# A change to a kernel

A Trainium2 kernel in raw Bass. Each change is traced through the code before it is run; then its result is given, and at the end why.

## The inputs

From the reference program:

~~~python
D_MODEL = 1024
BATCH = 1
SEQ = 512
DEPTH = 1
DEC_BATCH = 8
DEC_SEQ = 1
PAST_LEN = 512
PAGE_SIZE = 128
H_DIFF = 4
DH_DIFF = 64
H_DSA = 8
DH_DSA = 64
H_IDX = 8
DH_IDX = 64
TOPK_MAX = 256
N_GROUPS = 4
EXPERTS_PER_GROUP = 8
N_EXPERTS = N_GROUPS * EXPERTS_PER_GROUP
D_EXPERT = 512
TOP_K_EXPERTS = 2
ROPE_THETA = 10000.0
EPS = 1e-6
Q_BLOCK = 128
DSA_Q_BLOCK = 64
W_DIFF = H_DIFF * 2 * DH_DIFF
W_DSA = H_DSA * DH_DSA
W_IDX_Q = H_IDX * DH_IDX
SPLIT_SIZES = (W_DIFF, W_DIFF, W_DIFF, W_DSA, W_DSA, W_DSA, W_IDX_Q, DH_IDX, H_IDX, D_MODEL, D_MODEL)
P_TOTAL = 3 * W_DIFF + 3 * W_DSA + W_IDX_Q + DH_IDX + H_IDX + 2 * D_MODEL
kernel_name = 'diffattn_dsa_hiermoe_step'
~~~

The reference program's inputs, by name, type and shape:

~~~text
x_prompt: float32 [1, 512, 1024]
x_sample: float32 [8, 1, 1024]
cache_diff_k: float32 [1, 40, 128, 4, 2, 64]
cache_diff_v: float32 [1, 40, 128, 4, 128]
cache_dsa_k: float32 [1, 40, 128, 8, 64]
cache_dsa_v: float32 [1, 40, 128, 8, 64]
cache_idx_k: float32 [1, 40, 128, 64]
page_table: int32 [8, 4]
g_mix: float32 [1, 1024]
w_in: float32 [1, 1024, 5704]
g_q_diff: float32 [1, 64]
g_k_diff: float32 [1, 64]
lam_q1: float32 [1, 64]
lam_k1: float32 [1, 64]
lam_q2: float32 [1, 64]
lam_k2: float32 [1, 64]
g_subln: float32 [1, 128]
g_q_dsa: float32 [1, 64]
g_k_dsa: float32 [1, 64]
w_o_diff: float32 [1, 512, 1024]
w_o_dsa: float32 [1, 512, 1024]
w_out: float32 [1, 1024, 1024]
g_ffn: float32 [1, 1024]
w_group: float32 [1, 1024, 4]
w_router: float32 [1, 1024, 32]
w_gate: float32 [1, 32, 1024, 512]
w_up: float32 [1, 32, 1024, 512]
w_down: float32 [1, 32, 512, 1024]
~~~

## The kernel

This version passes the check below. Parts that the changes do not touch are left out, as marked.

~~~python
import concourse.bass as bass
from concourse import mybir
from contextlib import ExitStack
import numpy as np
F32, I32 = mybir.dt.float32, mybir.dt.int32
ALU = mybir.AluOpType
ACT = mybir.ActivationFunctionType
AX = mybir.AxisListType
D = 1024
KD = D // 128
SEQ, NS = 512, 8
NT = SEQ // 128
TILES = NT + 1
TOK = SEQ + NS
ROWS = [128] * NT + [NS]
H, DH = 8, 64
W = H * DH
NB = W // 128
PAGE, NPAGE = 128, 4
PAST = PAGE * NPAGE
# ... lines 21 to 37 left out
C_DH, C_DB, C_SB, C_END = 1070, 1074, 1082, 1086
# ... lines 39 to 58 left out
def rope_table():
    pos = np.full(128 * TILES, PAST, np.float32)
# ... lines 61 to 63 left out
    t = np.stack([np.cos(ang), np.cos(ang), np.sin(ang), np.sin(ang)], 1).astype(np.float32)
    return np.ascontiguousarray(t.reshape(TILES, 128, 2, DH).transpose(1, 2, 0, 3).reshape(128, -1))
class Chain:
    def __init__(self, eng, sem):
        self.eng, self.sem, self.n = eng, sem, 0
    def __call__(self, ins):
        self.n += 1
        ins.then_inc(self.sem, 1)
        self.eng.wait_ge(self.sem, self.n)
def bcast(ap, n, axis):
    shape = list(ap.shape)
    return ap.unsqueeze(axis).to_broadcast(shape[:axis] + [n] + shape[axis:])
ORDER = ["qi", "kw", "ks", "qs", "vs", "kd", "qd", "vd"]
UNITS = [(k, i) for k in ORDER for i in range(TILES)]
NORMED = ("ks", "qs", "kd", "qd")
TURNED = ("qi", "kw") + NORMED
STORED = ("kw", "ks", "kd", "vs", "vd")
WIDTH = {k: W for k in ORDER} | {"kw": DH + H}
NEXT_COLUMNS = [(OFF[k], WIDTH[k]) for k in ORDER] + [(OFF["gd"], W), (OFF["gd"] + W, W)]
def is_turned(unit):
# ... lines 84 to 89 stand in the diff
    for j in range(steps):
        for g in range(NB):
            last = nc.tensor.matmul(bank[32 * g:32 * g + NS, 0:128], xT[:, j, 0:NS], w[:, j, 128 * g:128 * g + 128],
                                    start=j == 0, stop=j == steps - 1)
    return last
def page_of(sp, s, b, n):
    if (b, n) in s.pages:
        return s.pages[b, n]
    return sp.value_load(s.ptab[0:1, NPAGE * b + n:NPAGE * b + n + 1], min_val=0, max_val=s.pool - 1)
def gather_rows(nc, s, n, rows):
    nc.gpsimd.indirect_dma_start(out=s.xg[n], out_offset=None, in_=s.rows[:, :],
                                 in_offset=bass.IndirectOffsetOnAxis(ap=rows, axis=0),
                                 bounds_check=TOK - 1, oob_is_err=False).then_inc(s.xg_in[n], 16)
def normalise_inputs(nc, io, s):
    with ExitStack() as ctx:
        sq = ctx.enter_context(nc.sbuf_tensor("n_sq", [128, D], F32))
        ms = ctx.enter_context(nc.sbuf_tensor("n_ms", [128, TILES], F32))
        rs = ctx.enter_context(nc.sbuf_tensor("n_rs", [128, TILES], F32))
        xn = ctx.enter_context(nc.sbuf_tensor("n_xn", [128, 2, D], F32))
        tp = ctx.enter_context(nc.psum_tensor("n_tp", [128, 2, 4, 128], F32))
        sem = lambda n: s.first_sems.append(nc.alloc_semaphore("n_" + n)) or s.first_sems[-1]
        x_in = [sem("x_first"), sem("x_rest")]
        consts_in, x_sq, x_scaled, turned, evicted, tables_in, scales = map(
            sem, ["consts_in", "x_sq", "x_scaled", "turned", "evicted", "tables_in", "scales"])
# ... lines 114 to 144 left out
        def _(dve):
            for i, p in enumerate(ROWS):
                dve.wait_ge(x_in[i > 0], 32 if i else 16)
                dve.wait_ge(scales, 2 * i + 2)
                if i >= 2:
                    dve.wait_ge(turned, 2 * (i - 1))
                nc.vector.tensor_scalar(xn[0:p, i % 2, :], s.x[0:p, i, :], rs[0:p, i:i + 1], None, ALU.mult).then_inc(x_scaled, 1)
                if i:
                    dve.wait_ge(tables_in, 80)
                    for e in range(2):
                        nc.vector.tensor_tensor(s.rg[:, i - 1, e], s.rope[:, e], bcast(s.gains[:, i - 1, :], TILES, 1), ALU.mult)
                for h in range(2):
                    dve.wait_ge(turned, 2 * i + h + 1)
                    nc.vector.tensor_tensor(s.xT[:, 4 * h:4 * h + 4, 128 * i:128 * i + p], tp[:, h, :, 0:p],
                                            bcast(s.gmix[:, 4 * h:4 * h + 4], p, 2), ALU.mult).then_inc(evicted, 1)
        @block.tensor
        def _(pe):
            pe.wait_ge(consts_in, 32)
            for i, p in enumerate(ROWS):
                pe.wait_ge(x_scaled, i + 1)
                for h in range(2):
                    if i:
                        pe.wait_ge(evicted, 2 * (i - 1) + h + 1)
                    for j in range(4):
                        last = nc.tensor.transpose(tp[:, h, j, 0:p], xn[0:p, i % 2, (4 * h + j) * 128:(4 * h + j + 1) * 128],
                                                   s.ident[0:p, 0:p])
                    last.then_inc(turned, 1)
IDX_FROM = 12
# ... lines 173 to 178 stand in the diff
    with ExitStack() as ctx:
        sb = lambda n, sh, dt=F32: ctx.enter_context(nc.sbuf_tensor("p_" + n, sh, dt))
        ps = lambda n, sh: ctx.enter_context(nc.psum_tensor("p_" + n, sh, F32))
        sem = lambda n: s.next_sems.append(nc.alloc_semaphore("p_" + n)) or s.next_sems[-1]
# ... lines 183 to 189 stand in the diff
        relu = sb("relu", [128, 2, W])
        m8 = sb("m8", [128, 8])
        score, score_s = [t for t in s.sel[1:]], s.sel_s
# ... lines 193 to 198 stand in the diff
        z = [ps(f"z{n}", [128, W]) for n in range(3)]
        tp = [ps(f"tp{n}", [128, W]) for n in range(2)]
        xs = [ps(f"xs{n}", [128, W]) for n in range(2)]
        ss = ps("ss", [64, PAST])
        (proj, z_free, squared, ms_ready, rs_ready, y_ready, turned, turn_out, pool_chain, chain, x_ready, x_free, relu_done, relu_used,
# ... lines 204 to 210 stand in the diff
        lsum, lexp = t0[:, 6 * DH:6 * DH + 2], t0[:, 6 * DH + 2:6 * DH + 4]
        nc.clear_and_free_semaphores(s.first_sems)
# ... lines 213 to 225 stand in the diff
            sp.dma_start(s.ptab[:], io["page_table"].rearrange("b n -> (b n)").unsqueeze(0)).then_inc(ptab_in, 16)
            for n, l in enumerate(("lam_q1", "lam_q2", "lam_k1", "lam_k2")):
                sp.dma_start(lams[:, n, :], io[l].to_broadcast([128, DH])).then_inc(lams_in, 16)
            sp.dma_start(s.gsub[:], io["g_subln"].rearrange("a p -> p a"), allow_slow_non_contiguous=True).then_inc(lams_in, 16)
            sp.wait_ge(ptab_in, 16)
            def index_pages(samples):
                for b in samples:
                    for n in range(NPAGE):
                        page = page_of(sp, s, b, n)
                        if n < KEPT_PAGES:
                            s.pages[b, n] = page
                        sp.dma_start(pages_i[:, n, b, :], io["cache_idx_k"][0, page]).then_inc(pages_in, 16)
            index_pages(range(NS // 2))
            for u, (k, i) in enumerate(UNITS):
                p = ROWS[i]
                if k in STORED:
                    sp.wait_ge(y_ready, u + 1)
                    dst = io["new_%s_%s" % (out_of[k], "p" if i < NT else "s")]
                    dst = dst[128 * i:128 * i + p] if i < NT else dst[:]
                    if k[0] == "v":
# ... lines 246 to 252 stand in the diff
                    sp.dma_start(s.queries[k[1]], s.row[k][:]).then_inc(q_stored, 16)
                if u == U - TILES + 1:
                    sp.wait_ge(q_stored, 32)
                    for b in range(2):
                        sp.dma_start(s.qB[:, b, :], s.queries["d"][b:b + 1, :].to_broadcast([128, W])).then_inc(s.qB_in[b], 16)
                    for n in range(KEY_PLACES):
                        page = page_of(sp, s, 0, n)
                        sp.dma_start(s.key_page[:, n, :], io["cache_diff_k"][0, page].rearrange("p h c d -> p (h c d)")).then_inc(s.key_in[n], 16)
                if i == NT:
                    sp.wait_ge(proj, u + 1)
                    off, n = NEXT_COLUMNS[c + 2]
                    sp.dma_start(s.w[:, c % 2, :, 0:n], io["w_in"][0][:, off:off + n]
# ... lines 265 to 279 stand in the diff
                if nt >= 2:
                    pe.wait_ge(turn_out, nt - 1)
# ... lines 282 to 291 stand in the diff
                nonlocal ne
                if 2 <= ne < PAIRS + 2:
                    pe.wait_ge(kTi_ready, ne - 1)
                elif ne >= PAIRS + 2:
# ... lines 296 to 302 stand in the diff
                    if i == 0:
                        pe.wait_ge(s.w_in[c % 2], 16 * (c // 2 + 1))
                    if u >= 3:
                        pe.wait_ge(z_free, u - 2)
                    if i == NT and k != "kw":
                        last = small_product(nc, z[u % 3], s.xT[:, :, SEQ:TOK], s.w[:, c % 2], KD)
                    else:
                        for j in range(KD):
# ... lines 311 to 317 stand in the diff
                    bank, r = take_bank(), 64 * (h % 2)
                    nc.tensor.matmul(bank[:, 0:128 * (t + 1)], qiT[r:r + 64, h // 2, 128 * t:128 * t + 128],
                                     kiT[r:r + 64, 0:128 * (t + 1)], start=True, stop=True).then_inc(x_ready, 1)
                if u == SAMPLE_AT:
                    pe.wait_ge(pages_in, 16 * NS * NPAGE)
                    pe.wait_ge(blk0, 3)
                    for step in range(PAIRS + 1):
                        if step < PAIRS:
                            bank = take_bank()
                            for n in range(NPAGE):
                                last = nc.tensor.transpose(bank[:, 128 * n:128 * n + 128],
                                                           pages_i[:, n, 2 * step:2 * step + 2, :].rearrange("p b d -> p (b d)"), s.ident[:])
                            last.then_inc(x_ready, 1)
                        if step == 0:
                            continue
                        b = step - 1
                        pe.wait_ge(kTi_ready, b + 1)
                        last = nc.tensor.matmul(ss[:], qblk[:, 64 * b:64 * b + 64], kTi[:, b % 2, :], start=b == 0, stop=b == PAIRS - 1)
                        last.then_inc(ss_ready, 1)
                    bank = take_bank()
                    pe.wait_ge(newk_ready, 2)
                    for b in range(PAIRS):
                        nc.tensor.matmul(bank[0:64, 0:1], qblk[:, 64 * b:64 * b + 64], newk[:, b:b + 1], start=b == 0, stop=b == PAIRS - 1)
                    pe.wait_ge(wi_ready, TILES)
                    nc.tensor.matmul(bank[0:64, 8:16], s.c[0:NS, C_E:C_ET], wi[0:NS, NT, :], start=True, stop=True).then_inc(x_ready, 1)
                if u == SAMPLE_AT + 1:
                    pe.wait_ge(samp, 3)
                    bank = take_bank()
                    nc.tensor.matmul(bank[0:NS, :], ew[:], relu_s[:, 0:PAST], start=True, stop=True).then_inc(x_ready, 1)
                    bank = take_bank()
                    nc.tensor.matmul(bank[0:NS, 0:1], ew[:], relu_s[:, PAST:PAST + 1], start=True, stop=True).then_inc(x_ready, 1)
# ... lines 349 to 355 stand in the diff
                if u < U and UNITS[u][1] == NT and UNITS[u][0] != "kw":
                    act.wait_ge(proj, u + 1)
                    if u >= TILES:
                        act.wait_ge(y_ready, u - TILES + 1)
                    for g in range(NB):
                        nc.scalar.copy(zs[:, 128 * g:128 * g + 128], z[u % 3][32 * g:32 * g + NS, 0:128]).then_inc(zs_ready, 1)
                    nz += NB
                    act.wait_ge(zs_ready, nz)
                if u < U and UNITS[u][0] in NORMED:
                    p = ROWS[UNITS[u][1]]
                    act.wait_ge(proj, u + 1)
                    if ns >= 2:
# ... lines 368 to 375 stand in the diff
                    bank = tp[nt % 2]
                    if k == "kw":
                        ins = nc.scalar.copy(kiT[:, 128 * i:128 * i + 128] if i < NT else kiTs[:], bank[:, 0:p])
                    elif k == "qi" and i == NT:
                        act.wait_ge(blk0, 1)
                        for r in range(2):
                            dst = qblk[64 * r:64 * r + 64].rearrange("d (b c) -> d b c", c=80)[:, :, 8 * r:8 * r + H]
                            nc.scalar.copy(dst, bank[0:DH, 0:NS * H].rearrange("d (h b r) -> d r b h", h=H, r=2)[:, r]).then_inc(blk0, 1)
                    else:
                        dst = (qiT if k == "qi" else s.T[k])[:, :, 128 * i:128 * i + p]
                        ins = nc.scalar.copy(dst, bank[:, 0:NB * p].rearrange("f (j t) -> f j t", j=NB))
                    if not (k == "qi" and i == NT):
                        ins.then_inc(turn_out, 1)
                    else:
                        act.wait_ge(blk0, 3)
                        act.sem_inc(turn_out, 1)
                    nt += 1
                for t, h in extras.get(u, ()):
                    act.wait_ge(x_ready, X_SAMPLE + nx + 1)
# ... lines 395 to 399 left out
                if u == SAMPLE_AT:
                    act.wait_ge(turn_out, turned_before(2 * TILES))
# ... lines 402 to 410 left out
                    nc.scalar.activation(relu_s[:, 0:PAST], ss[:], ACT.Relu, scale=DH ** -0.5).then_inc(samp, 1)
                    act.wait_ge(x_ready, PAIRS + 1)
                    nc.scalar.activation(relu_s[:, PAST:PAST + 1], xs[PAIRS % 2][0:64, 0:1], ACT.Relu, scale=DH ** -0.5).then_inc(samp, 1)
        @block.gpsimd
        def _(pool):
            n = 0
            nc.gpsimd.memset(qblk[:], 0.0).then_inc(blk0, 1)
            for u, (k, i) in enumerate(UNITS):
                if k in NORMED:
# ... lines 420 to 428 left out
        def _(dve):
            link = Chain(dve, chain)
            nm = nr = nx = 0
            nturn = 0
            heads = lambda ap: ap.rearrange("p (h d) -> p h d", h=H)
            def sums(u):
                nonlocal nm
                k, i = UNITS[u]
                if k in NORMED:
                    p = ROWS[i]
                    dve.wait_ge(squared, nm + 1)
                    if nm >= 2:
                        dve.wait_ge(rs_ready, nm - 1)
                    nc.vector.tensor_reduce(ms[0:p, nm % 2, :], heads(sq[0:p, nm % 2, :]), AX.X, ALU.add).then_inc(ms_ready, 1)
                    nm += 1
            def finish(u):
                nonlocal nr
                k, i = UNITS[u]
                p = ROWS[i]
                bank = z[u % 3]
                dve.wait_ge(proj, u + 1)
# ... lines 450 to 459 stand in the diff
                    dve.sem_inc(y_ready, 1)
                    return
                if k == "kw":
                    n, hh = DH, 1
                    src = bank[0:p, 0:DH].unsqueeze(1)
                    cos, sin = s.rope[0:p, 0, i, :], s.rope[0:p, 1, i, :]
                elif k == "qi":
                    n, hh = W, H
                    src = heads(bank[0:p, :])
                    cos, sin = s.rope[0:p, 0, i, :], s.rope[0:p, 1, i, :]
                else:
                    n, hh = W, H
                    g = ("ks", "qs", "kd", "qd").index(k)
                    cos, sin = s.rg[0:p, g, 0, i, :], s.rg[0:p, g, 1, i, :]
                    dve.wait_ge(rs_ready, nr + 1)
                    nc.vector.tensor_tensor(heads(t0[0:p, :]), heads(bank[0:p, :]), bcast(rs[0:p, nr % 2, :], DH, 2), ALU.mult).then_inc(z_free, 1)
                    dve.wait_ge(z_free, u + 1)
                    nr += 1
# ... lines 478 to 484 stand in the diff
                last = nc.vector.tensor_tensor(vb, src, bcast(sin, hh, 1), ALU.mult)
                if k in NORMED:
                    link(last)
                else:
                    last.then_inc(z_free, 1)
                    dve.wait_ge(z_free, u + 1)
                hd = DH // 2
# ... lines 492 to 500 stand in the diff
                link(nc.vector.max(m8[0:buf.shape[0], :], buf))
                link(nc.vector.match_replace(buf, m8[0:buf.shape[0], :], buf, TAKEN))
            def masks():
                while rounds:
                    take8(rounds.pop(0))
                for t in range(1, NT):
                    nc.vector.tensor_scalar(score[t - 1][:], score[t - 1][:], TAKEN, MASKED, ALU.not_equal, ALU.mult)
                nc.vector.tensor_scalar(score_s[:], score_s[:], TAKEN, MASKED, ALU.not_equal, ALU.mult)
            for u in range(U):
                k, i = UNITS[u]
                if u == 2:
                    dve.wait_ge(lams_in, 80)
                    link(nc.vector.tensor_tensor(lprod, lams[:, 0:2, :], lams[:, 2:4, :], ALU.mult))
                    nc.vector.tensor_reduce(lsum, lprod, AX.X, ALU.add).then_inc(lam_sum, 1)
                if u == 4:
                    dve.wait_ge(lam_exp, 1)
                    link(nc.vector.tensor_tensor(s.neglam[:], lexp[:, 1:2], lexp[:, 0:1], ALU.subtract))
# ... lines 518 to 525 stand in the diff
                    if nx == 0:
                        dve.wait_ge(wi_ready, TILES)
                    dve.wait_ge(relu_done, nx + 1)
                    acc = score[t - 1]
                    ins = nc.vector.scalar_tensor_tensor(acc[:], relu[:, nx % 2, 0:n], wi[:, t, h:h + 1],
                                                         s.c[:, C_E - n:C_E] if h == 0 else acc[:], ALU.mult, ALU.add)
                    ins.then_inc(relu_used, 1)
                    dve.wait_ge(relu_used, nx + 1)
                    dve.sem_inc(x_free, 1)
                    nx += 1
                    if h == H - 1:
                        rounds += [score[t - 1][:]] * TK_ROUNDS
                if u == SAMPLE_AT:
                    dve.wait_ge(x_ready, PAIRS + 1)
                    dve.wait_ge(samp, 2)
                    link(nc.vector.tensor_tensor(wtmp[:], xs[PAIRS % 2][0:64, 8:16], s.c[0:64, C_HM:C_IOTA], ALU.mult))
                    link(nc.vector.tensor_reduce(wcol[:], wtmp[:], AX.X, ALU.add))
                    link(nc.vector.tensor_scalar(ew[:], s.c[0:64, C_ET:C_HM], wcol[:], None, ALU.mult))
                    dve.sem_inc(samp, 1)
                    dve.sem_inc(x_free, 1)
                if u == SAMPLE_AT + 1:
                    dve.wait_ge(x_ready, PAIRS + 2)
                    link(nc.vector.tensor_copy(score_s[:, 0:PAST], xs[(PAIRS + 1) % 2][0:NS, :]))
                    dve.sem_inc(x_free, 1)
                    dve.wait_ge(x_ready, PAIRS + 3)
                    link(nc.vector.tensor_copy(score_s[:, PAST:PAST + 1], xs[PAIRS % 2][0:NS, 0:1]))
                    dve.sem_inc(x_free, 1)
                    rounds += [score_s[:]] * TK_ROUNDS
# ... lines 554 to 560 stand in the diff
JOB_OF = {n: next(q for q, j in enumerate(JOBS) if j[3] >= n) for n in range(len(A_UNITS))}
LAG = 3
STEPS = len(A_UNITS) + LAG + 1
PASSES = [(k, c) for k in range(2) for c in range(2)]
GATES = [(q, i) for q in range(len(PASSES)) for i in range(TILES)]
GATE_PARTS = [(u, j) for u, (q, i) in enumerate(GATES) for j in range(KD if i < NT else 1)]
GATE_FROM, GATE_RATE = 1, 2
def gate_parts(step):
    first = GATE_RATE * (step - GATE_FROM)
    return GATE_PARTS[max(first, 0):max(first + GATE_RATE, 0)] if step < STEPS else GATE_PARTS[GATE_RATE * (STEPS - GATE_FROM):]
GATE_DONE = [next(n for n in range(STEPS + 1) if (u, KD - 1 if i < NT else 0) in gate_parts(n)) for u, (q, i) in enumerate(GATES)]
SQUARES_OF_TILE = [max(n for n, (t, kind, h) in enumerate(A_UNITS) if (t, kind) == (tile, "d")) for tile in range(NT)]
KEYS = [(k, b, n) for k in "ds" for b in range(NS) for n in range(NPAGE)]
KEY_FROM, KEY_PLACES = 3, 4
CACHE = dict(kd="cache_diff_k", ks="cache_dsa_k", vd="cache_diff_v", vs="cache_dsa_v")
def attend_prompt(nc, io, s):
    UN, JN = len(A_UNITS), len(JOBS)
    with ExitStack() as ctx:
        sb = lambda n, sh, dt=F32: ctx.enter_context(nc.sbuf_tensor("a_" + n, sh, dt))
        ps = lambda n, sh: ctx.enter_context(nc.psum_tensor("a_" + n, sh, F32))
        sem = lambda n: ctx.enter_context(nc.semaphore("a_" + n))
# ... lines 582 to 588 left out
        T = [ps(f"T{n}", [128, W]) for n in range(2)]
        O = [ps(f"O{n}", [128, W]) for n in range(2)]
        G = [ps(f"G{n}", [128, W]) for n in range(2)]
        (chain, scored, max_ready, p_ready, combined, turned, copied, pv_done, o_sq, o_ms, o_rs,
         pool_chain, o_ready, o_turned, o_done, gate_made, gate_out, k_used, k_summed, inv_ready, p_scaled, s_out) = map(sem, (
             "chain scored max_ready p_ready combined turned copied pv_done o_sq o_ms o_rs "
             "pool_chain o_ready o_turned o_done gate_made gate_out k_used k_summed inv_ready p_scaled s_out").split())
        O_d, O_s = O
        w_more = [sem(f"w_more{n}") for n in range(2)]
        logit_stored = [sem(f"logit_stored{n}") for n in range(2)]
# ... lines 599 to 605 left out
        turns = []
        for q in range(JN):
            turns += [("job", q)] + [("out", t) for t in range(NT) if last_job[t, "d"] == q - 3]
        bank_of = {use: T[x % 2] for x, use in enumerate(turns)}
# ... lines 610 to 631 left out
        def _(pe):
            used = 0
            def take_turn():
                nonlocal used
                if used >= 2:
                    what, x = turns[used - 2]
# ... lines 638 to 642 left out
            def turn(q):
                t, kind, h, n = JOBS[q]
                if kind == "d":
                    pe.wait_ge(combined, pairs_before(n + 1))
                    src = mix[:, (pairs_before(n + 1) - 1) % 2, :]
                else:
                    pe.wait_ge(p_scaled, singles_before(n + 1))
                    src = prob[:, n % 4, :]
                take_turn()
                for b in range(t + 1):
                    last = nc.tensor.transpose(bank_of["job", q][:, 128 * b:128 * b + 128], src[:, 128 * b:128 * b + 128], s.ident[:])
                last.then_inc(turned, 1)
# ... lines 655 to 674 left out
            def turn_output(t):
                pe.wait_ge(o_ready, t + 1)
                take_turn()
                for j in range(NB):
                    last = nc.tensor.transpose(bank_of["out", t][:, 128 * j:128 * j + 128], on[:, 128 * j:128 * j + 128], s.ident[:])
# ... lines 680 to 695 left out
            for n in range(STEPS):
# ... lines 697 to 705 left out
                while q < jobs_upto(n):
                    turn(q)
# ... lines 708 to 715 left out
        def _(act):
            q = 0
            pieces = 0
            def copy(q):
                t = JOBS[q][0]
                act.wait_ge(turned, q + 1)
# ... lines 722 to 747 left out
            for n in range(STEPS):
                if n < UN:
                    t, kind, h = A_UNITS[n]
                    act.wait_ge(max_ready, n + 1)
                    if n >= 4:
                        if A_UNITS[n - 4][1] == "d":
                            act.wait_ge(combined, pairs_before(n - 3) + (A_UNITS[n - 4][2] % 2 == 0))
                        else:
                            act.wait_ge(turned, JOB_OF[n - 4] + 1)
# ... lines 757 to 794 left out
        def _(dve):
            link = Chain(dve, chain)
            def combine(n):
# ... lines 798 to 800 left out
                if m > 2:
                    q2 = [q for q, j in enumerate(JOBS) if j[1] == "d"][m - 3]
                    dve.wait_ge(turned, q2 + 1)
# ... lines 804 to 819 left out
            def output_turned(t):
                dve.wait_ge(o_turned, t + 1)
                nc.vector.tensor_scalar(s.oT["d"][:, :, 128 * t:128 * t + 128], bank_of["out", t][:].rearrange("p (j q) -> p j q", j=NB),
                                        s.gsub[:], None, ALU.mult).then_inc(o_done, 1)
            def output_s(t):
                dve.wait_ge(pv_done, last_job[t, "s"] + 1)
                nc.vector.tensor_copy(s.oT["s"][:, :, 128 * t:128 * t + 128], O_s[:].rearrange("p (j q) -> p j q", j=NB)).then_inc(s_out, 1)
# ... lines 827 to 862 left out
RING = 3
# ... lines 864 to 879 left out
def merge(nc, io, s):
    R = NS * H
    with ExitStack() as ctx:
        sb = lambda n, sh, dt=F32: ctx.enter_context(nc.sbuf_tensor("g_" + n, sh, dt))
        ps = lambda n, sh: ctx.enter_context(nc.psum_tensor("g_" + n, sh, F32))
        sem = lambda n: ctx.enter_context(nc.semaphore("g_" + n))
# ... lines 886 to 894 left out
        sc, pr, selb = (scp[0:R, 516 * n:516 * n + PAST + 1] for n in range(3))
# ... lines 896 to 920 left out
        (made, g_exp, gs_exp, y_read, chain, merged_ready, turned, mt_out, summed, x_done, x_in, sel_up, sel_read, nk_ready, nk_up,
         nk_read, sc_ready, max_ready, p_ready, weights, p_turned, a_ready, v_used, o_ready, ov_ready, ext_ready,
         oq_ready, o_sum, orr_ready, o_rs, oT_ready, ms_ready, zeros_ready) = map(sem, (
             "made g_exp gs_exp y_read chain merged_ready turned mt_out summed x_done x_in sel_up sel_read nk_ready nk_up "
             "nk_read sc_ready max_ready p_ready weights p_turned a_ready v_used o_ready ov_ready ext_ready "
             "oq_ready o_sum orr_ready o_rs oT_ready ms_ready zeros_ready").split())
        (wr_in, wr_ready, x_sq, pool_chain, rms, hn_ready, h_turned, hT_out, logits, differ, decided, weighed, ranked, tab_in, shares_in, tabled,
         table_ready) = map(sem, ("wr_in wr_ready x_sq pool_chain rms hn_ready h_turned hT_out logits differ decided weighed ranked tab_in "
                                  "shares_in tabled table_ready").split())
        w_out_in = [sem(f"w_out_in{n}") for n in range(2)]
        gate_in = [sem(f"gate_in{n}") for n in range(2)]
        page_in = [sem(f"page_in{n}") for n in range(PLACES)]
# ... lines 933 to 936 left out
        def _(sp):
# ... lines 938 to 952 left out
            sp.wait_ge(turned, 2 * TILES)
# ... lines 954 to 984 left out
        def _(pe):
            def product(m):
# ... lines 987 to 990 left out
                bank = ring[m % RING]
# ... lines 992 to 994 left out
                x = s.oT["ds"[k]]
                if i == NT:
                    last = small_product(nc, bank, x[:, :, SEQ:TOK], w, NB)
                else:
                    for j in range(NB):
                        last = nc.tensor.matmul(bank[:], x[:, j, 128 * i:128 * i + 128], w[:, j, :], start=j == 0, stop=j == NB - 1)
                last.then_inc(made, 1)
            def turn(i):
                p = ROWS[i]
                src = merged[:, i] if i < NT else merged_s[:]
                for h in range(2):
                    if i == NT:
                        pe.wait_ge(ms_ready, 1)
                    else:
                        pe.wait_ge(merged_ready, 2 * i + h + 1)
                    if order(i):
                        pe.wait_ge(mt_out, half(i, h) - 2)
                    for j in range(4):
                        last = nc.tensor.transpose(B[h][:, 128 * j:128 * j + p], src[:, 128 * (4 * h + j):128 * (4 * h + j) + 128],
                                                   s.ident[0:p, 0:p])
                    last.then_inc(turned, 1)
# ... lines 1016 to 1031 left out
            def values(c, b):
# ... lines 1033 to 1044 left out
                if b % group == group - 1:
                    nc.tensor.matmul(acc[0:32, :], aN[k][:, 32 * (b // group):32 * (b // group) + 32], s.row["v" + k], start=False,
                                     stop=True, skip_group_check=True).then_inc(o_ready, 1)
            def extract(n):
# ... lines 1049 to 1051 left out
                dst, e, w = ((S0[:, 0:32], C_DB, NS), (S0[:, 128:144], C_SB, 4), (O[:, 0:16], C_SB, 4))[n]
                for j in range(NB):
                    last = nc.tensor.matmul(dst[:, w * j:w * j + w], prod[:, 128 * j:128 * j + 128], s.c[:, e:e + w], start=True, stop=True)
                last.then_inc(ext_ready, 1)
            def norm(i, h):
# ... lines 1057 to 1062 left out
                for j in range(4):
                    last = nc.tensor.transpose(ring[h][:, 128 * j:128 * j + p], s.x[0:p, i, 128 * (4 * h + j):128 * (4 * h + j) + 128],
                                               s.ident[0:p, 0:p])
# ... lines 1066 to 1078 left out
            def rank(i):
                a, p = order(i), ROWS[i]
                pe.wait_ge(decided, a + 1)
                dst = ring[2][0:p, 128 + 32 * (a % 2):160 + 32 * (a % 2)]
                last = nc.tensor.matmul(dst, s.c[0:p, C_LT:C_LT + p], C[0:p, :], start=True, stop=a == 0, skip_group_check=True)
                if a:
                    last = nc.tensor.matmul(dst, s.c[:, C_ONE:C_ONE + p], s.Cpre[:], start=False, stop=True, skip_group_check=True)
# ... lines 1086 to 1103 left out
            nc.tensor.matmul(P[0:R, :], s.c[0:NS, C_E:C_ET], s.sel_s[:, 0:PAST], start=True, stop=True)
            nc.tensor.matmul(O[0:R, 0:1], s.c[0:NS, C_E:C_ET], s.sel_s[:, PAST:PAST + 1], start=True, stop=True).then_inc(sel_up, 1)
            m = 0
            for sl in range(SLOTS_A):
                if sl == SLOTS_A - 1:
                    turn(0)
# ... lines 1110 to 1131 left out
                if sl in SOFTMAX_AT:
                    k = SOFTMAX_AT[sl]
                    for n in range(NPAGE):
                        last = nc.tensor.transpose(P[0:R, 128 * n:128 * n + 128], sT[k][:, n, :], s.ident[:])
                    last.then_inc(sc_ready, 1)
                if sl - 1 in SOFTMAX_AT:
                    i = "ds".index(SOFTMAX_AT[sl - 1])
                    pe.wait_ge(weights, 2 * i + 2)
                    for n in range(NPAGE):
                        nc.tensor.transpose(P[:, 64 * n:64 * n + R], pr[:, 128 * n:128 * n + 128], s.ident[0:R, 0:R])
                    nc.tensor.matmul(P[0:NS, 256:256 + R], s.c[0:R, C_ET:C_HM], dg[:], start=True, stop=True).then_inc(p_turned, 1)
            turn(1)
# ... lines 1144 to 1152 left out
            turn(NT)
# ... lines 1154 to 1160 left out
            turn(2)
# ... lines 1162 to 1169 left out
            turn(3)
# ... lines 1171 to 1181 left out
        def _(act):
# ... lines 1183 to 1190 left out
            def copy(i):
                p = ROWS[i]
                x = mT[order(i) % 2]
                for h in range(2):
                    act.wait_ge(turned, half(i, h))
# ... lines 1196 to 1274 left out
        def _(dve):
# ... lines 1276 to 1278 left out
            def merge_tile(m):
# ... lines 1280 to 1286 left out
                dst = merged[:, i, W * c:W * c + W]
                v.tensor_tensor(branch[:] if k else dst, ring[m % RING][:], g, ALU.mult).then_inc(y_read, 1)
                if k:
                    dve.wait_ge(y_read, m + 1)
                    v.tensor_tensor(dst, dst, branch[:], ALU.add).then_inc(merged_ready, 1)
# ... lines 1292 to 1302 left out
            def largest(k):
                i = "ds".index(k)
                dve.wait_ge(sc_ready, i + 1)
                if k == "d":
                    link(v.tensor_copy(sc[:, 0:PAST], P[0:R, :]))
                    link(v.tensor_copy(sc[:, PAST:PAST + 1], snew[:, i:i + 1]))
                else:
                    link(v.tensor_tensor(sc[:, 0:PAST], P[0:R, :], selb[:, 0:PAST], ALU.add))
                    link(v.tensor_tensor(sc[:, PAST:PAST + 1], snew[:, i:i + 1], selb[:, PAST:PAST + 1], ALU.add))
                link(v.tensor_reduce(mx[:, i:i + 1], sc[:], AX.X, ALU.max))
                v.tensor_scalar(nb[:, i:i + 1], mx[:, i:i + 1], -DH ** -0.5, None, ALU.mult).then_inc(max_ready, 1)
            def weigh(k):
# ... lines 1315 to 1324 left out
                v.tensor_scalar(dg[:], s.ident[0:R, 0:R], pr[:, PAST:PAST + 1], None, ALU.mult).then_inc(weights, 1)
# ... lines 1326 to 1346 left out
            def samples_out(n, src):
                dve.wait_ge(ext_ready, n + 2)
                v.tensor_copy(s.oT["s"][:, :, SEQ + 4 * n:SEQ + 4 * n + 4], src.rearrange("p (j b) -> p j b", j=NB)).then_inc(oT_ready, 1)
            def branches():
                for q, (k, c) in enumerate(PASSES):
# ... lines 1352 to 1354 left out
                    dst = merged_s[:, W * c:W * c + W]
                    for g in range(NB):
                        cols = slice(128 * g, 128 * g + 128)
                        ins = v.tensor_tensor((branch[0:NS, :] if k else dst)[:, cols], ring[m % RING][32 * g:32 * g + NS, 0:128],
# ... lines 1359 to 1361 left out
                    if k:
                        link(v.tensor_tensor(dst, dst, branch[0:NS, :], ALU.add))
# ... lines 1364 to 1417 left out
            link(v.tensor_copy(selb[:, 0:PAST], P[0:R, :]))
            link(v.tensor_copy(selb[:, PAST:PAST + 1], O[0:R, 0:1]))
            dve.sem_inc(sel_read, 1)
            for i, k in enumerate("ds"):
                link(v.tensor_tensor(prod[0:NS, :], s.row["q" + k], s.row["k" + k], ALU.mult))
# ... lines 1423 to 1429 left out
            for sl in range(SLOTS_A):
# ... lines 1431 to 1442 left out
                if sl == OD_AT + 4:
                    dve.wait_ge(o_rs, 1)
                    link(v.tensor_scalar(orr[:], orx[:], s.gsub[:], None, ALU.mult))
                    v.tensor_tensor(s.oT["d"][:, :, SEQ:TOK], jb(od[:]), jb(orr[:]), ALU.mult).then_inc(oT_ready, 1)
# ... lines 1447 to 1495 left out
def experts(nc, io, s):
    with ExitStack() as ctx:
        sb = lambda n, sh, dt=F32: ctx.enter_context(nc.sbuf_tensor("e_" + n, sh, dt))
        ps = lambda n, sh: ctx.enter_context(nc.psum_tensor("e_" + n, sh, F32))
        sem = lambda n: ctx.enter_context(nc.semaphore("e_" + n))
# ... lines 1501 to 1521 left out
        G, U, Y = ([ps(f"{k}{n}", [128, w]) for n in range(2)] for k, w in (("G", W), ("U", W), ("Y", W)))
        (x_turned, xT_out, g_done, u_done, gated, chain, a_ready, a_turned, aT_out, d_done, y_out, idx_ready, x_started, y_added, y_passed, counted, extra_chain, extra_in,
         extra_tabled, extra_ready) = map(sem, (
# ... lines 1525 to 1532 left out
        def turn_rows(j):
            for b in range(KD):
                last = nc.tensor.transpose(TX[:, b, :], xg[j][:, 128 * b:128 * b + 128], s.ident[0:CAP, 0:CAP])
            return last
        def up_product(bank, j, n, r):
            for b in range(KD):
                for h in range(2):
                    last = nc.tensor.matmul(pair(bank[CAP * h:CAP * h + CAP, 0:HW]), xT[:, j, b, :], own(s.ew[n][r][:, b, :], h),
                                            start=b == 0, stop=b == KD - 1)
            return last
        def turn_hidden():
            for f in range(2):
                last = nc.tensor.transpose(AT[:, f, :], every(a[:], f), s.ident[:])
            return last
        def down_product(bank, r):
            for b in range(4):
                for h in range(2):
                    last = nc.tensor.matmul(bank[CAP * h:CAP * h + CAP, :], aT[:, b % 2, CAP * (b // 2):CAP * (b // 2) + CAP],
# ... lines 1551 to 1574 left out
        def _(pe):
# ... lines 1576 to 1582 left out
            for e in range(NE):
# ... lines 1584 to 1597 left out
                up_product(U[j], j, 1, r).then_inc(u_done, 1)
# ... lines 1599 to 1609 left out
            def step(pe, b):
# ... lines 1611 to 1618 left out
                up_product(U[0], 0, 1, 0).then_inc(u_done, 1)
# ... lines 1620 to 1653 left out
        def _(dve):
# ... lines 1655 to 1704 left out
            for e in range(NE):
# ... lines 1706 to 1720 left out
                v.tensor_tensor(a[:], den[:], U[j][:, 0:HW], ALU.mult).then_inc(a_ready, 1)
# ... lines 1722 to 1727 left out
            def step(dve, b):
# ... lines 1729 to 1734 left out
                v.tensor_tensor(a[:], den[:], U[0][:, 0:HW], ALU.mult).then_inc(a_ready, 1)
# ... lines 1736 to 1775 left out
def step_kernel(nc, io):
# ... lines 1777 to 1785 left out
    with ExitStack() as top:
        sb = tensors(top, "k_")
        sem = lambda n: top.enter_context(nc.semaphore(n))
        s.x = sb("x", [128, TILES, D])
        s.c = sb("c", [128, C_END])
        s.ident = s.c[:, C_ID:C_LT]
        s.xT = sb("xT", [128, KD, TOK])
        s.w = sb("w", [128, 2, KD, W])
        s.oTs = sb("oT", [128, 2, NB, TOK])
        s.oT = {k: s.oTs[:, n] for n, k in enumerate("ds")}
        s.neglam, s.gsub = sb("neglam", [128, 1]), sb("gsub", [128, 1])
        s.rowbuf = sb("rows", [128, 6, W])
        s.row = {k: s.rowbuf[0:NS, n, :] for n, k in enumerate(NORMED + ("vs", "vd"))}
        s.sel_s = sb("sel_s", [NS, PAST + 1])
# ... lines 1800 to 1803 left out
        s.w_in = [sem(f"w_in{n}") for n in range(2)]
        s.key_in = [sem(f"key_in{n}") for n in range(KEY_PLACES)]
        s.v_stored = sem("v_stored")
        s.qB_in = [sem(f"qB_in{n}") for n in range(2)]
        s.wo_in = [sem(f"wo_in{n}") for n in range(2)]
        with ExitStack() as att:
            sb = tensors(att, "t_")
            s.T = {k: sb("T" + k, [128, NB, SEQ]) for k in NORMED}
# ... lines 1812 to 1828 left out
        sb = tensors(top, "x_")
# ... lines 1830 to 1847 left out
        s.ew_in = [[sem(f"ew_in{n}{j}") for j in range(DEPTH)] for n in range(3)]
        s.xg_in = [sem(f"xg_in{n}") for n in range(2)]
        s.x_stored, s.h_stored = sem("x_stored"), sem("h_stored")
# ... lines 1851 to 1859 left out
def kernel(**inputs):
# ... lines 1861 to 1866 left out
    io = {n[3:]: nc.dram_tensor(n, a.shape, mybir.dt.from_np(a.dtype), kind="ExternalInput").ap() for n, a in arrays.items()}
    for name, shape, _ in OUTPUTS:
        io[name] = nc.dram_tensor("out_" + name, shape, F32, kind="ExternalOutput").ap()
# ... lines 1870 to 1872 left out
~~~

## The check

Each version is built for the chip and then run in the instruction-level simulator with its race detector on. The run must end, and the outputs must be finite and agree with the reference within bounds. A version can fail by a data race, a semaphore race, a deadlock, NaN or inf, wrong values, a read of memory that it has not written, or a refusal by the build. The simulator fills memory that was never written with NaN and refuses most reads of bytes that still belong to an earlier tile.

## Change 1, to the kernel above

~~~diff
--- before.py
+++ after.py
@@ -84,6 +84,13 @@
     return unit[0] in TURNED and (unit[1] < NT or unit[0] in ("qi", "kw"))
 def turned_before(u):
     return sum(is_turned(v) for v in UNITS[:u])
+def turns(u):
+    i, first = u % TILES, TILES * 2
+    if i == NT:
+        return []
+    near = [v for v in ([u - 3, u - 2] if i == 0 else [u - 2]) if v < first]
+    far = [v for v in ([u - 4, u - 3] if i == 2 else [u - 3] if i == 3 else [u - 4]) if v >= first]
+    return [v for v in near + far if v >= 0 and is_turned(UNITS[v])]
 def normed_before(u):
     return sum(k in NORMED for k, _ in UNITS[:u])
 def small_product(nc, bank, xT, w, steps):
@@ -173,6 +180,7 @@
 IDX_STEPS = [(t, h) for t in range(1, NT) for h in range(H)]
 TK_ROUNDS = TOPK // 8
 KEPT_PAGES = 3
+ROWS_KEPT = 6
 PAIRS = NS // 2
 def project(nc, io, s):
     U = len(UNITS)
@@ -183,7 +191,6 @@
         sq = sb("sq", [128, 2, W])
         ms, rs = sb("ms", [128, 2, H]), sb("rs", [128, 2, H])
         t0, ta, tb = sb("t0", [128, W]), sb("ta", [128, W]), sb("tb", [128, W])
-        y = sb("y", [128, 4, W])
         qiT, kiT = sb("qiT", [128, NB, SEQ]), sb("kiT", [128, SEQ])
         kiTs = sb("kiTs", [128, NS])
         wi = sb("wi", [128, TILES, H])
@@ -193,6 +200,9 @@
         zs = sb("zs", [NS, W])
         pages_i = s.oT["d"][:].rearrange("p j t -> p (j t)")[:, 0:NS * NPAGE * DH].rearrange("p (n b d) -> p n b d", b=NS, n=NPAGE)
         kTi = s.oT["s"].rearrange("p j t -> p (j t)")[:, 0:2 * PAST].rearrange("p (a k) -> p a k", a=2)
+        more = s.oT["s"].rearrange("p j t -> p (j t)")
+        y4 = sb("y", [128, 4, W])
+        y = [y4[:, n, :] for n in range(4)] + [more[:, 2 * PAST + W * n:2 * PAST + W * n + W] for n in range(ROWS_KEPT - 4)]
         qblk, newk = sb("qblk", [128, 80 * PAIRS]), sb("newk", [128, PAIRS])
         relu_s = sb("relu_s", [64, PAST + 1])
         wcol, wtmp, ew = sb("wcol", [64, 1]), sb("wtmp", [64, H]), sb("ew", [64, NS])
@@ -204,7 +214,7 @@
          wi_ready, ptab_in, pages_in, kTi_ready, ss_ready, samp, blk0, zs_ready, newk_ready) = map(sem, (
              "proj z_free squared ms_ready rs_ready y_ready turned turn_out pool_chain chain x_ready x_free relu_done "
              "relu_used wi_ready ptab_in pages_in kTi_ready ss_ready samp blk0 zs_ready newk_ready").split())
-        stored = [sem(f"stored{n}") for n in range(4)]
+        stored = [sem(f"stored{n}") for n in range(ROWS_KEPT)]
         lams_in, lam_sum, lam_exp, q_stored = map(sem, "lams_in lam_sum lam_exp q_stored".split())
         lams = t0[:, 0:4 * DH].rearrange("p (n d) -> p n d", n=4)
         lprod = t0[:, 4 * DH:6 * DH].rearrange("p (n d) -> p n d", n=2)
@@ -213,13 +223,14 @@
         block = ctx.enter_context(nc.Block())
         SAMPLE_AT = IDX_FROM
         X_SAMPLE = PAIRS + 3
-        extras = {IDX_FROM + 2 + n // 2: IDX_STEPS[n:n + 2] for n in range(0, len(IDX_STEPS), 2)}
+        prompt_units = [u for u in range(IDX_FROM + 2, U) if UNITS[u][1] < NT]
+        extras = {prompt_units[n // 2]: IDX_STEPS[n:n + 2] for n in range(0, len(IDX_STEPS), 2)}
         y_of = {}
-        slot_stores = [0, 0, 0, 0]
+        slot_stores = [0] * ROWS_KEPT
         for u, (k, i) in enumerate(UNITS):
             if k in STORED and k[0] == "k":
-                slot_stores[u % 4] += 1
-            y_of[u] = slot_stores[u % 4]
+                slot_stores[u % ROWS_KEPT] += 1
+            y_of[u] = slot_stores[u % ROWS_KEPT]
         out_of = dict(kw="ki", ks="ks", kd="kd", vs="vs", vd="vd")
         @block.sync
         def _(sp):
@@ -246,7 +257,7 @@
                         sp.dma_start(dst, s.v[k][:, i, :] if i < NT else s.row[k][:]).then_inc(s.v_stored, 16)
                     else:
                         n = DH if k == "kw" else W
-                        sp.dma_start(dst, y[0:p, u % 4, 0:n]).then_inc(stored[u % 4], 16)
+                        sp.dma_start(dst, y[u % ROWS_KEPT][0:p, 0:n]).then_inc(stored[u % ROWS_KEPT], 16)
                 c = u // TILES
                 if k in ("qd", "qs") and i == NT:
                     sp.wait_ge(y_ready, u + 1)
@@ -265,15 +276,13 @@
                                  .rearrange("(j p) c -> p j c", p=128)).then_inc(s.w_in[c % 2], 16)
                 if u == TILES - 1:
                     index_pages(range(NS // 2, NS))
-            for n in range(4):
+            for n in range(ROWS_KEPT):
                 sp.wait_ge(stored[n], 16 * slot_stores[n])
         @block.tensor
         def _(pe):
             nt = ne = 0
             def turn(u):
                 nonlocal nt
-                if u < 0 or not is_turned(UNITS[u]):
-                    return
                 k, i = UNITS[u]
                 p = ROWS[i]
                 pe.wait_ge(y_ready, u + 1)
@@ -282,10 +291,10 @@
                 bank = tp[nt % 2]
                 if k == "qi" and i == NT:
                     for h in range(H):
-                        last = nc.tensor.transpose(bank[0:DH, NS * h:NS * h + NS], y[0:p, u % 4, DH * h:DH * h + DH], s.ident[0:p, 0:p])
+                        last = nc.tensor.transpose(bank[0:DH, NS * h:NS * h + NS], y[u % ROWS_KEPT][0:p, DH * h:DH * h + DH], s.ident[0:p, 0:p])
                 else:
                     for j in range(1 if k == "kw" else NB):
-                        last = nc.tensor.transpose(bank[:, p * j:p * j + p], y[0:p, u % 4, 128 * j:128 * j + 128], s.ident[0:p, 0:p])
+                        last = nc.tensor.transpose(bank[:, p * j:p * j + p], y[u % ROWS_KEPT][0:p, 128 * j:128 * j + 128], s.ident[0:p, 0:p])
                 last.then_inc(turned, 1)
                 nt += 1
             def take_bank():
@@ -296,7 +305,7 @@
                     pe.wait_ge(x_free, ne - 1 - PAIRS)
                 ne += 1
                 return xs[(ne - 1) % 2]
-            for u in range(U + 2):
+            for u in range(U):
                 if u < U:
                     k, i = UNITS[u]
                     c, p = u // TILES, ROWS[i]
@@ -311,7 +320,8 @@
                             last = nc.tensor.matmul(z[u % 3][0:p, 0:WIDTH[k]], s.xT[:, j, 128 * i:128 * i + p],
                                                     s.w[:, c % 2, j, 0:WIDTH[k]], start=j == 0, stop=j == KD - 1)
                     last.then_inc(proj, 1)
-                turn(u - 2)
+                for v in turns(u):
+                    turn(v)
                 if u == IDX_FROM:
                     pe.wait_ge(turn_out, turned_before(2 * TILES))
                 for t, h in extras.get(u, ()):
@@ -349,7 +359,7 @@
         @block.scalar
         def _(act):
             ns = nt = nx = nz = 0
-            for u in range(U + 2):
+            for u in range(U):
                 if u == 2:
                     act.wait_ge(lam_sum, 1)
                     nc.scalar.activation(lexp, lsum, ACT.Exp).then_inc(lam_exp, 1)
@@ -368,8 +378,7 @@
                         act.wait_ge(ms_ready, ns - 1)
                     nc.scalar.activation(sq[0:p, ns % 2, :], (z[u % 3][0:p, :] if p > NS else zs[:]), ACT.Square).then_inc(squared, 1)
                     ns += 1
-                v = u - 2
-                if v >= 0 and is_turned(UNITS[v]):
+                for v in turns(u):
                     k, i = UNITS[v]
                     p = ROWS[i]
                     act.wait_ge(turned, nt + 1)
@@ -450,10 +459,10 @@
                 if i == NT and k != "kw":
                     bank = zs
                     dve.wait_ge(zs_ready, NB * sum(j == NT and q != "kw" for q, j in UNITS[:u + 1]))
-                if u >= 4:
-                    dve.wait_ge(turned, turned_before(u - 3))
-                    if y_of[u - 4]:
-                        dve.wait_ge(stored[u % 4], 16 * y_of[u - 4])
+                if u >= ROWS_KEPT:
+                    dve.wait_ge(turned, turned_before(u - ROWS_KEPT + 1))
+                    if y_of[u - ROWS_KEPT]:
+                        dve.wait_ge(stored[u % ROWS_KEPT], 16 * y_of[u - ROWS_KEPT])
                 if k[0] == "v":
                     nc.vector.tensor_copy(s.v[k][:, i, :] if i < NT else s.row[k][:], bank[0:p, :]).then_inc(z_free, 1)
                     dve.wait_ge(z_free, u + 1)
@@ -478,7 +487,7 @@
                     src = heads(t0[0:p, :])
                 va = ta[0:p, 0:n].rearrange("p (h d) -> p h d", h=hh)
                 vb = tb[0:p, 0:n].rearrange("p (h d) -> p h d", h=hh)
-                vy = y[0:p, u % 4, 0:n].rearrange("p (h d) -> p h d", h=hh)
+                vy = y[u % ROWS_KEPT][0:p, 0:n].rearrange("p (h d) -> p h d", h=hh)
                 nc.vector.tensor_tensor(va, src, bcast(cos, hh, 1), ALU.mult)
                 if k == "kw":
                     nc.vector.tensor_scalar(wi[0:p, i, :], bank[0:p, DH:DH + H], float(np.float32(H ** -0.5)), None, ALU.mult).then_inc(wi_ready, 1)
@@ -492,9 +501,9 @@
                 link(nc.vector.tensor_tensor(vy[:, :, 0:hd], va[:, :, 0:hd], vb[:, :, hd:DH], ALU.subtract))
                 link(nc.vector.tensor_tensor(vy[:, :, hd:DH], va[:, :, hd:DH], vb[:, :, 0:hd], ALU.add))
                 if k == "kw":
-                    link(nc.vector.tensor_copy(y[0:p, u % 4, DH:2 * DH], y[0:p, u % 4, 0:DH]))
+                    link(nc.vector.tensor_copy(y[u % ROWS_KEPT][0:p, DH:2 * DH], y[u % ROWS_KEPT][0:p, 0:DH]))
                 if i == NT and k in NORMED:
-                    link(nc.vector.tensor_copy(s.row[k][:], y[0:NS, u % 4, :]))
+                    link(nc.vector.tensor_copy(s.row[k][:], y[u % ROWS_KEPT][0:NS, :]))
                 dve.sem_inc(y_ready, 1)
             rounds = []
             def take8(buf):
@@ -518,8 +527,10 @@
                     link(nc.vector.tensor_scalar(s.neglam[:], s.neglam[:], -LAM_INIT, None, ALU.add))
                     link(nc.vector.tensor_scalar(s.gsub[:], s.gsub[:], 1.0 - LAM_INIT, None, ALU.mult))
                 sums(u)
-                if k in NORMED and rounds:
+                if k in NORMED and i < NT and rounds:
                     take8(rounds.pop(0))
+                if u == U - 1:
+                    masks()
                 finish(u)
                 for t, h in extras.get(u, ()):
                     n = 128 * (t + 1)
@@ -554,7 +565,6 @@
                 for _ in range(0 if i == NT else 2 if k in NORMED else 5):
                     if rounds:
                         take8(rounds.pop(0))
-            masks()
 KQV = dict(d=("qd", "kd", "vd"), s=("qs", "ks", "vs"))
 A_UNITS = [(t, kind, h) for t in range(NT) for kind in "ds" for h in range(H)]
 JOBS = [(t, kind, h if kind == "s" else h // 2, n) for n, (t, kind, h) in enumerate(A_UNITS) if kind == "s" or h % 2]
~~~

### Trace

1. The diff, in order.
- New `turns(u)`: which units PE transposes and ACT evacuates at step u.
- `ROWS_KEPT = 6`.
- `y` changes from `[128, 4, W]` to a list of six: four in `y4`, two in `more`, a view of `s.oT["s"]`.
- `stored` grows to six semaphores, and `slot_stores`/`y_of` go modulo 6.
- `extras` is keyed by prompt units only.
- SP stores read `y[u % ROWS_KEPT]`, and the final waits cover six.
- PE and ACT loops run to U instead of U + 2.
- DVE `finish` waits with distance 6.
- `take8` is skipped at i == NT, and `masks()` moves before `finish(U - 1)`.

2. `turns`, run by hand, with U = 40 and `first` = 10. The near set gives u=2→0, 3→1, 4→none, 5→2,3, 6→4, 7→5, 8→6, 9→none, 10→7,8 and 11→9. The far set gives 12→none, 13→10, 15→11, 16→12, 17→13 (14 is dropped by `is_turned`), 18→15, 20→16, 21→17, 22→18 and 23→20 (a v unit, dropped). Then 28→25, 30→26, 31→27, 32→28, 33→30, 35→31, 36→32 and 37→33. Every turned unit appears once and in rising order, and the last is at 37, inside range(40). Losing two loop trips therefore loses no unit. PE and ACT call the same function, so `turned` and `nt` number the same units.

3. Do the two new slots fit, and on whose bytes? `s.oT["s"]` has NB*TOK = 4*520 = 2080 elements per partition. `kTi` takes 0..1023, `y[4]` takes 1024..1535 and `y[5]` takes 1536..2047. `pages_i` lies in `s.oT["d"]`, the other half of `oTs`. The printed writers of `oT["s"]` outside this view are `output_s`, `samples_out` and similar, in later functions. There is no overlap in the printed lines. PE reads SBUF, DVE writes it and DMA reads it, so fp32 slices at dim 0 are legal. The `y4` size is that of the old `y`.

4. Is a slot overwritten before its readers end? `finish(u)` waits `turned_before(u - ROWS_KEPT + 1)`, which counts turned units 0..u-6. At u=16 the slot is 4, its old owner is unit 10, and `turned_before(11)` = 11, met by PE's turn(10) at step 13. The stores by slot are 0: 6,12; 1: 7,13,25; 2: 8,14,26; 3: 9,27; 4: 10,28; 5: 5,11,29. `finish(31)` waits `stored[1]` at 48 and `finish(33)` waits `stored[3]` at 32, both exact totals.

5. Could one `stored` semaphore have two DMAs in flight, so that a count is met by a mixture? Unit 13's store on slot 1 is issued after `y_ready` 14, and `finish(13)` first waits `stored[1]` >= 16 for unit 7. Unit 25's store likewise follows the wait for 32 made in `finish(19)`. For v units the waits stand before `if k[0] == "v"`, so no link is skipped. At the end SP waits on all six totals, so nothing reads `oT["s"]` after the block.

6. Does the later turning close a cycle with the slots? `finish(w)` needs unit w-6 turned, and that happens at PE step w-2 at the latest. PE step w-2 needs `z_free` w-4, which is `finish(w-5)`. The chain falls back strictly. A turn at step u reads unit u-2 at the latest, so `finish(u-2)` is needed; PE has already issued `proj` for u, and what that finish needs from PE and ACT comes from earlier steps. No cycle forms.

7. The transpose banks on double steps. At u=5, turn(2) waits `turn_out` 1 and turn(3) waits 2, both ACT copies of steps 2 and 3. At u=10, nt=7 and 8 wait 6 and 7, and item 6 was copied at ACT step 8. In ACT at step 10, the `proj` wait comes before the turns and PE issues that product first. ACT's wait on `ms_ready` for ns-2 asks for an earlier `sums`, reached after finishes already shown free. The two banks alternate by `nt % 2` on both sides.

8. The sample stage at u=12. PE waits `turn_out` for `turned_before(10)` = 10. Units 0..9 are all turned by step 11, and ACT copies them by its own step 11 before its identical wait at 12. `qiT`, `kiT`, `kiTs` and `qblk` are therefore complete. That wait would have hung if any of the ten slipped past 12; unit 9 at step 11 is the closest.

9. The extras. `prompt_units` is 15..18, 20..23, 25..28, 30..33, 35..38, which is 20 entries. There are 24 steps, hence 12 pairs, on units 15..28 without 19 and 24. The index `n // 2` reaches 11, in range. The three engines read the same dictionary, so the order of x banks after the seven sample banks stays the same. t=1 closes at 18, t=2 at 23 and t=3 at 28, and each appends its rounds then.
DVE extras(u) wait for ACT's relu, which follows ACT turns(u), which need finishes of u-2 or older. DVE has passed `finish(u)` by then. PE's `take_bank` needs `x_free` from earlier extras only, so this also runs down.

10. `masks()` before `finish(39)`. All `rounds +=` lines ran by u=28, so the flush is complete, and afterwards `rounds` is empty for the tail loop. Skipping `take8` at sample tiles only leaves those rounds for later units. Each `take8` is linked, so the mask multiplications see completed `match_replace` results. Does anyone need `finish(39)` during `masks()`? PE step 39 needs `z_free` 37, ACT needs `y_ready` 35, and only SP waits for 40, so there is delay and no hang. `finish(39)` copies into `s.row["vd"]` from `zs`, apart from the score buffers.

11. `zs` reuse and `t0`. ACT at NT unit u waits `y_ready` u-4, so `finish(u-5)` has read `zs`; for u=14 that covers unit 9 and, before it, unit 4. The `lams` view of `t0` is used at u=2..4, and t0's first rotary use is unit 10. Neither moved.

12. Names and hidden lines. Each printed use of `y` has the list form, with `[0:p, ...]` on a 2-D view. Lines 395-399, 402-410 and 420-428 are not shown; nothing printed suggests they index `y`. The `turns = []` in `attend_prompt` is local to it. The two extra semaphores join `s.next_sems` through `sem`.

13. Weighing. No fault was met. The riskiest new access is DVE writing `y[4]` and `y[5]` inside `s.oT["s"]` while late transposes and stores still read them. It is closed by `dve.wait_ge(turned, turned_before(u - ROWS_KEPT + 1))` with the `stored` wait, and by the offset `2 * PAST` that clears `kTi`. The remaining doubt lies in unseen lines. The forecast is that the version passes.

Verdict before the run: it passes the check (chance of passing: 91 in 100).

### Result

The version passed the check. It also gave the right result on a Trainium2 chip.

## Why change 1 passed

A near version deadlocked:

~~~text
DeadlockException: Deadlock detected!
simulate(): machine quiescent with 43 timeline(s) still parked — deadlock:
  core 0 I-1043: parked on SemWait { wait: SyncWait { sync_type: semaphore, id: 131, ant_name: Some("p_x_free"), wait_mode: sem_ge_imm, wait_value: Some(2), wait_reg: None }, receive_overhead_ns: 29 }
  core 0 I-1627: parked on SemWait { wait: SyncWait { sync_type: semaphore, id: 130, ant_name: Some("p_x_ready"), wait_mode: sem_ge_imm, wait_value: Some(8), wait_reg: None }, receive_overhead_ns: 8 }
[cut]
~~~

From that version to this one:

~~~diff
--- before.py
+++ after.py
@@ -224,5 +224,5 @@
         SAMPLE_AT = IDX_FROM
         X_SAMPLE = PAIRS + 3
-        prompt_units = [u for u in range(IDX_FROM + 1, U) if UNITS[u][1] < NT]
+        prompt_units = [u for u in range(IDX_FROM + 2, U) if UNITS[u][1] < NT]
         extras = {prompt_units[n // 2]: IDX_STEPS[n:n + 2] for n in range(0, len(IDX_STEPS), 2)}
         y_of = {}
~~~

The tightest place is the start of the extras in `prompt_units = [u for u in range(IDX_FROM + 2, U) if UNITS[u][1] < NT]`. ACT waits `x_ready` at `X_SAMPLE + nx + 1` with `X_SAMPLE = PAIRS + 3` = 7, so all seven sample increments must precede the first extra. Step 12 gives five and step 13 gives two. Unit 14 is a sample tile, so the first extra comes at 15 and is the eighth.

The near version starts at `IDX_FROM + 1` and admits unit 13. PE's extras loop stands before `if u == SAMPLE_AT + 1:`, so both extras of step 13 take increments 6 and 7. PE's next `take_bank` has `ne` = 7 and waits `x_free` 7 - 1 - 4 = 2. DVE has given one, at `SAMPLE_AT`. The second must follow `relu_done` for the first extra, and ACT waits `x_ready` 8 before that relu. PE would supply 8 only after the parked wait. The message shows exactly `p_x_free` 2 and `p_x_ready` 8; that these are PE and ACT is likely, since it names no engine. The rule is the code's own count.

The six row slots hold separately through the `turned` and `stored` waits.

The trace in hindsight. The forecast was right, but no step tested the count that the near version breaks. Step 9 has one inference that does not hold and one false statement. From "The three engines read the same dictionary" it concludes that the order of x banks stays. The order does stay in this version, but the near version shares the dictionary too and deadlocks; what is needed is that the first extra comes after seven `x_ready` increments, met at 15. The false statement is that `take_bank` needs `x_free` from earlier extras only: the first two extras wait 2 and 3, given by the sample stage. Step 13 ranks slot reuse as riskiest and omits this count. Steps 4 to 6 close the slots soundly. Step 12 rested on left-out lines; the pass settles that doubt in the simulator, and the reported chip result was right too.

To carry over. When work sharing a ring of banks is moved to other loop steps, recount any fixed offset such as `X_SAMPLE` against the order in which the producer issues within a step; a shared schedule table alone does not keep it true.
